# MoE expert weight stream: two-tile lookahead across chunk phases, paced ACT/DVE work, and reassigned spare buffers

A Trainium2 kernel in Tile, reviewed for correctness before it was run.

## The reference

~~~python
import math
import jax, jax.numpy as jnp
from jax import lax
import numpy as np
D_MODEL = 1024
BATCH = 1
SEQ = 256
DEPTH = 2
HEAD_DIM = D_MODEL // 16
A_HEADS = 4
B_HEADS = 4
C_HEADS = 8
C_KV_HEADS = 2
DIFF_DK = HEAD_DIM // 2
DIFF_DV = HEAD_DIM
CMP_LEN = 32
CMP_STRIDE = 16
CMP_HIDDEN = 2 * HEAD_DIM
SLC_BLOCK = 64
SLC_TOPN = 16
NSA_WINDOW = 512
SWA_WINDOW = 128
QBLK = 128
N_EXPERTS = 8
TOP_K = 2
D_FF_EXPERT = 7 * D_MODEL // 2
D_FF_DENSE = 2816
MOE_BLK = 256
PLE_DIM = 256
LN_EPS = 1e-5
NEG_INF = -1e30
FORCE_SCORE = 1e9
DN_ALPHA = (2 * DEPTH) ** 0.25
DN_BETA = (8 * DEPTH) ** -0.25
N_DENSE = (DEPTH + 1) // 2
N_MOE = DEPTH // 2
PROJ_SIZES = (A_HEADS * HEAD_DIM, 6 * HEAD_DIM, 3 * A_HEADS,
              B_HEADS * 2 * DIFF_DK, B_HEADS * 2 * DIFF_DK, B_HEADS * DIFF_DV,
              C_HEADS * HEAD_DIM, C_KV_HEADS * HEAD_DIM, C_KV_HEADS * HEAD_DIM)
N_PROJ = sum(PROJ_SIZES)
kernel_name = 'hybrid_nsa_diff_swa_moe_deepnorm'
def layer_norm(x, g, b):
    xf = x.astype(jnp.float32)
    mu = jnp.mean(xf, axis=-1, keepdims=True)
    var = jnp.mean(jnp.square(xf - mu), axis=-1, keepdims=True)
    return ((xf - mu) * lax.rsqrt(var + LN_EPS) * g + b).astype(x.dtype)
def rms_norm(x, g):
    xf = x.astype(jnp.float32)
    y = xf * lax.rsqrt(jnp.mean(jnp.square(xf), axis=-1, keepdims=True) + LN_EPS) * g
    return y.astype(x.dtype)
def masked_softmax(s, mask):
    s = jnp.where(mask, s.astype(jnp.float32), NEG_INF)
    m = jnp.max(s, axis=-1, keepdims=True)
    e = jnp.where(mask, jnp.exp(s - m), 0.0)
    return e / jnp.maximum(jnp.sum(e, axis=-1, keepdims=True), 1e-30)
def sink_softmax(s, mask, sink):
    s = jnp.where(mask, s.astype(jnp.float32), NEG_INF)
    sink = sink.astype(jnp.float32)
    m = jnp.maximum(jnp.max(s, axis=-1, keepdims=True), sink)
    e = jnp.where(mask, jnp.exp(s - m), 0.0)
    return e / (jnp.sum(e, axis=-1, keepdims=True) + jnp.exp(sink - m))
def alibi_slopes():
    n = A_HEADS + B_HEADS + C_HEADS
    s = 2.0 ** (-8.0 * jnp.arange(1, n + 1, dtype=jnp.float32) / n)
    rest = s[C_HEADS:]
    return rest[0::2], rest[1::2], s[:C_HEADS]
def band_blocks(a, n_prev):
    B, T = a.shape[:2]
    nb = T // QBLK
    pad = [(0, 0), (n_prev * QBLK, 0)] + [(0, 0)] * (a.ndim - 2)
    c = jnp.pad(a, pad).reshape(B, nb + n_prev, QBLK, *a.shape[2:])
    return jnp.concatenate([c[:, i:i + nb] for i in range(n_prev + 1)], axis=2)
def banded_attention(q, k, v, window, slopes, sinks):
    B, T, G, R, dh = q.shape
    nb = T // QBLK
    n_prev = window // QBLK
    kw = (n_prev + 1) * QBLK
    kb = band_blocks(k, n_prev)
    vb = band_blocks(v, n_prev)
    qb = q.reshape(B, nb, QBLK, G, R, dh)
    qq = jnp.arange(QBLK)[:, None]
    kk = jnp.arange(kw)[None, :]
    dist = n_prev * QBLK + qq - kk
    s_pos = (jnp.arange(nb)[:, None, None] - n_prev) * QBLK + kk[None]
    mask = (((dist >= 0) & (dist < window))[None] & (s_pos >= 0))[None, :, None, None]
    s = jnp.einsum('bnqgrd,bnkgd->bngrqk', qb, kb).astype(jnp.float32) * (dh ** -0.5)
    s = s - slopes[:, :, None, None] * dist.astype(jnp.float32)
    if sinks is None:
        p = masked_softmax(s, mask)
    else:
        p = sink_softmax(s, mask, sinks[:, :, None, None])
    o = jnp.einsum('bngrqk,bnkgd->bnqgrd', p.astype(v.dtype), vb)
    return o.reshape(B, T, G, R, dh)
def compress_blocks(kv, pos, w1, w2):
    B, T, dh = kv.shape
    n_chunk = T // CMP_STRIDE
    r = CMP_LEN // CMP_STRIDE
    n_cmp = n_chunk - r + 1
    c = kv.reshape(B, n_chunk, CMP_STRIDE, dh)
    blocks = jnp.concatenate([c[:, i:i + n_cmp] for i in range(r)], axis=2) + pos
    h = jax.nn.gelu(blocks.reshape(B, n_cmp, CMP_LEN * dh) @ w1)
    return h @ w2
def selected_attention(q, k, v, idx, slopes):
    B, T, H, dh = q.shape
    n = idx.shape[-1]
    nsl = T // SLC_BLOCK
    nq = T // QBLK
    kb = k.reshape(B, nsl, SLC_BLOCK, dh)
    vb = v.reshape(B, nsl, SLC_BLOCK, dh)
    qc = q.reshape(B, nq, QBLK, H, dh).transpose(1, 0, 2, 3, 4)
    ic = idx.reshape(B, nq, QBLK, n).transpose(1, 0, 2, 3)
    bidx = jnp.arange(B)[:, None, None]
    off = jnp.arange(SLC_BLOCK)
    def one(args):
        qj, ij, j = args
        kg = kb[bidx, ij].reshape(B, QBLK, n * SLC_BLOCK, dh)
        vg = vb[bidx, ij].reshape(B, QBLK, n * SLC_BLOCK, dh)
        s_pos = (ij[..., None] * SLC_BLOCK + off).reshape(B, QBLK, n * SLC_BLOCK)
        dist = (j * QBLK + jnp.arange(QBLK))[None, :, None] - s_pos
        s = jnp.einsum('bqhd,bqkd->bqhk', qj, kg).astype(jnp.float32) * (dh ** -0.5)
        s = s - slopes[None, None, :, None] * dist.astype(jnp.float32)[:, :, None, :]
        p = masked_softmax(s, (dist >= 0)[:, :, None, :])
        return jnp.einsum('bqhk,bqkd->bqhd', p.astype(vg.dtype), vg)
    o = lax.map(one, (qc, ic, jnp.arange(nq)))
    return o.transpose(1, 0, 2, 3, 4).reshape(B, T, H, dh)
def nsa_mixer(q, k_cmp, v_cmp, k_slc, v_slc, k_win, v_win, gates, cmp_pos, cmp_w1, cmp_w2, slopes):
    B, T, H, dh = q.shape
    kc = compress_blocks(k_cmp, cmp_pos[0], cmp_w1[0], cmp_w2[0])
    vc = compress_blocks(v_cmp, cmp_pos[1], cmp_w1[1], cmp_w2[1])
    n_cmp = kc.shape[1]
    t = jnp.arange(T)
    c_start = jnp.arange(n_cmp) * CMP_STRIDE
    dist_c = (t[:, None] - (c_start + CMP_LEN - 1)[None, :]).astype(jnp.float32)
    s_c = jnp.einsum('bthd,bnd->bthn', q, kc).astype(jnp.float32) * (dh ** -0.5)
    s_c = s_c - slopes[None, :, None] * dist_c[:, None, :]
    p_c = masked_softmax(s_c, (dist_c >= 0)[:, None, :])
    o_c = jnp.einsum('bthn,bnd->bthd', p_c.astype(vc.dtype), vc)
    nsl = T // SLC_BLOCK
    s_start = jnp.arange(nsl) * SLC_BLOCK
    overlap = jnp.clip(jnp.minimum(c_start[:, None] + CMP_LEN, s_start[None, :] + SLC_BLOCK)
                       - jnp.maximum(c_start[:, None], s_start[None, :]), 0, None).astype(jnp.float32) / CMP_LEN
    imp = jnp.einsum('bthn,nj->btj', p_c, overlap)
    t_blk = t // SLC_BLOCK
    j = jnp.arange(nsl)
    forced = (j[None] == 0) | (j[None] == t_blk[:, None]) | (j[None] == t_blk[:, None] - 1)
    future = j[None] > t_blk[:, None]
    imp = jnp.where(forced[None], FORCE_SCORE, jnp.where(future[None], -1.0, imp))
    _, idx = lax.top_k(imp, min(SLC_TOPN, nsl))
    o_s = selected_attention(q, k_slc, v_slc, idx, slopes)
    o_w = banded_attention(q[:, :, None], k_win[:, :, None], v_win[:, :, None],
                           NSA_WINDOW, slopes[None], None)[:, :, 0]
    o = gates[..., 0:1] * o_c + gates[..., 1:2] * o_s + gates[..., 2:3] * o_w
    return o.reshape(B, T, H * dh)
def diff_attention(q, k, v, lam, slopes):
    B, T, H, _, dk = q.shape
    nq = T // QBLK
    qc = q.reshape(B, nq, QBLK, H, 2, dk).transpose(1, 0, 2, 3, 4, 5)
    s_pos = jnp.arange(T)
    def one(args):
        qj, j = args
        dist = (j * QBLK + jnp.arange(QBLK))[:, None] - s_pos[None, :]
        bias = -slopes[:, None, None] * dist.astype(jnp.float32)
        s = jnp.einsum('bqhcd,bkhcd->bchqk', qj, k).astype(jnp.float32) * (dk ** -0.5) + bias
        p = masked_softmax(s, dist >= 0)
        w = p[:, 0] - lam * p[:, 1]
        return jnp.einsum('bhqk,bkhd->bqhd', w.astype(v.dtype), v)
    o = lax.map(one, (qc, jnp.arange(nq)))
    return o.transpose(1, 0, 2, 3, 4).reshape(B, T, H, -1)
def swiglu(h, wg, wu, wd):
    return (jax.nn.silu(h @ wg) * (h @ wu)) @ wd
def moe_swiglu(x, w_router, w_gate, w_up, w_down):
    B, T, D = x.shape
    n_tok = B * T
    xf = x.reshape(n_tok, D)
    logits = (xf @ w_router).astype(jnp.float32)
    top_logit, top_e = lax.top_k(logits, TOP_K)
    gate = jax.nn.softmax(top_logit, axis=-1)
    n_asg = n_tok * TOP_K
    e_flat = top_e.reshape(n_asg)
    tok_flat = jnp.arange(n_asg) // TOP_K
    g_flat = gate.reshape(n_asg)
    order = jnp.argsort(e_flat)
    e_sorted = e_flat[order]
    counts = jnp.bincount(e_flat, length=N_EXPERTS)
    padded = (counts + MOE_BLK - 1) // MOE_BLK * MOE_BLK
    pad_end = jnp.cumsum(padded)
    start = jnp.cumsum(counts) - counts
    dest = pad_end[e_sorted] - padded[e_sorted] + jnp.arange(n_asg) - start[e_sorted]
    n_blk = -(-n_asg // MOE_BLK) + N_EXPERTS
    cap = n_blk * MOE_BLK
    tok_buf = jnp.zeros((cap,), jnp.int32).at[dest].set(tok_flat[order])
    g_buf = jnp.zeros((cap,), jnp.float32).at[dest].set(g_flat[order])
    blk_e = jnp.minimum(jnp.sum(pad_end[None, :] <= (jnp.arange(n_blk) * MOE_BLK)[:, None], axis=-1),
                        N_EXPERTS - 1)
    x_buf = xf[tok_buf].reshape(n_blk, MOE_BLK, D)
    def expert_block(args):
        xb, e = args
        return swiglu(xb, w_gate[e], w_up[e], w_down[e])
    y = lax.map(expert_block, (x_buf, blk_e)).reshape(cap, D)
    out = jnp.zeros((n_tok, D), jnp.float32).at[tok_buf].add(y.astype(jnp.float32) * g_buf[:, None])
    return out.astype(x.dtype).reshape(B, T, D)
def setup_inputs(seed: int = 0) -> dict:
    key = jax.random.key(seed)
    keys = iter(jax.random.split(key, 32))
    def nrm(shape, scale):
        return jax.random.normal(next(keys), shape, jnp.float32) * scale
    D = D_MODEL
    return {
        'x': nrm((BATCH, SEQ, D), 1.0),
        'p': nrm((DEPTH, BATCH, SEQ, PLE_DIM), 1.0),
        'w_in': nrm((DEPTH, D, N_PROJ), D ** -0.5),
        'cmp_pos': nrm((DEPTH, 2, CMP_LEN, HEAD_DIM), 0.1),
        'cmp_w1': nrm((DEPTH, 2, CMP_LEN * HEAD_DIM, CMP_HIDDEN), (CMP_LEN * HEAD_DIM) ** -0.5),
        'cmp_w2': nrm((DEPTH, 2, CMP_HIDDEN, HEAD_DIM), CMP_HIDDEN ** -0.5),
        'diff_lambda': nrm((DEPTH, 4, DIFF_DK), 0.1),
        'diff_subln': 1.0 + nrm((DEPTH, DIFF_DV), 0.1),
        'sinks': nrm((DEPTH, C_HEADS), 1.0),
        'w_out': nrm((DEPTH, D, D), D ** -0.5 * DN_BETA),
        'ln1_g': 1.0 + nrm((DEPTH, D), 0.1),
        'ln1_b': nrm((DEPTH, D), 0.02),
        'ffn_w_gate': nrm((N_DENSE, D, D_FF_DENSE), D ** -0.5),
        'ffn_w_up': nrm((N_DENSE, D, D_FF_DENSE), D ** -0.5),
        'ffn_w_down': nrm((N_DENSE, D_FF_DENSE, D), D_FF_DENSE ** -0.5 * DN_BETA),
        'moe_router': nrm((N_MOE, D, N_EXPERTS), D ** -0.5),
        'moe_w_gate': nrm((N_MOE, N_EXPERTS, D, D_FF_EXPERT), D ** -0.5),
        'moe_w_up': nrm((N_MOE, N_EXPERTS, D, D_FF_EXPERT), D ** -0.5),
        'moe_w_down': nrm((N_MOE, N_EXPERTS, D_FF_EXPERT, D), D_FF_EXPERT ** -0.5 * DN_BETA),
        'ln2_g': 1.0 + nrm((DEPTH, D), 0.1),
        'ln2_b': nrm((DEPTH, D), 0.02),
        'ple_gate': nrm((DEPTH, D, D), D ** -0.5),
        'ple_proj': nrm((DEPTH, PLE_DIM, D), PLE_DIM ** -0.5 * DN_BETA),
        'ln3_g': 1.0 + nrm((DEPTH, D), 0.1),
        'ln3_b': nrm((DEPTH, D), 0.02),
    }
def reference(x, p, w_in, cmp_pos, cmp_w1, cmp_w2, diff_lambda, diff_subln, sinks, w_out,
              ln1_g, ln1_b, ffn_w_gate, ffn_w_up, ffn_w_down, moe_router, moe_w_gate, moe_w_up,
              moe_w_down, ln2_g, ln2_b, ple_gate, ple_proj, ln3_g, ln3_b):
    B, T, _ = x.shape
    slopes_a, slopes_b, slopes_c = alibi_slopes()
    offs = np.cumsum(PROJ_SIZES)[:-1].tolist()
    for i in range(DEPTH):
        proj = jnp.einsum('btd,dn->btn', x, w_in[i])
        q_a, kv_a, g_a, q_b, k_b, v_b, q_c, k_c, v_c = jnp.split(proj, offs, axis=-1)
        kv_a = kv_a.reshape(B, T, 6, HEAD_DIM)
        o_a = nsa_mixer(q_a.reshape(B, T, A_HEADS, HEAD_DIM),
                        kv_a[:, :, 0], kv_a[:, :, 1], kv_a[:, :, 2], kv_a[:, :, 3], kv_a[:, :, 4], kv_a[:, :, 5],
                        jax.nn.sigmoid(g_a).reshape(B, T, A_HEADS, 3),
                        cmp_pos[i], cmp_w1[i], cmp_w2[i], slopes_a)
        lam_init = 0.8 - 0.6 * math.exp(-0.3 * i)
        dl = diff_lambda[i].astype(jnp.float32)
        lam = jnp.exp(jnp.sum(dl[0] * dl[1])) - jnp.exp(jnp.sum(dl[2] * dl[3])) + lam_init
        o_b = diff_attention(q_b.reshape(B, T, B_HEADS, 2, DIFF_DK), k_b.reshape(B, T, B_HEADS, 2, DIFF_DK),
                             v_b.reshape(B, T, B_HEADS, DIFF_DV), lam, slopes_b)
        o_b = rms_norm(o_b, diff_subln[i]) * (1.0 - lam_init)
        o_c = banded_attention(q_c.reshape(B, T, C_KV_HEADS, C_HEADS // C_KV_HEADS, HEAD_DIM),
                               k_c.reshape(B, T, C_KV_HEADS, HEAD_DIM), v_c.reshape(B, T, C_KV_HEADS, HEAD_DIM),
                               SWA_WINDOW, slopes_c.reshape(C_KV_HEADS, -1), sinks[i].reshape(C_KV_HEADS, -1))
        mix = jnp.concatenate([o_a, o_b.reshape(B, T, -1), o_c.reshape(B, T, -1)], axis=-1) @ w_out[i]
        x = layer_norm(DN_ALPHA * x + mix, ln1_g[i], ln1_b[i])
        if i % 2 == 0:
            f = swiglu(x, ffn_w_gate[i // 2], ffn_w_up[i // 2], ffn_w_down[i // 2])
        else:
            f = moe_swiglu(x, moe_router[i // 2], moe_w_gate[i // 2], moe_w_up[i // 2], moe_w_down[i // 2])
        x = layer_norm(DN_ALPHA * x + f, ln2_g[i], ln2_b[i])
        e = jax.nn.sigmoid(x @ ple_gate[i]) * (p[i] @ ple_proj[i])
        x = layer_norm(DN_ALPHA * x + e, ln3_g[i], ln3_b[i])
    return x
_drawn_inputs = setup_inputs
def setup_inputs(seed=0):
    import zlib
    import numpy as np
    out = dict(_drawn_inputs(seed))
    spreads = {}
    factors = {'cmp_pos': 4.46, 'diff_lambda': 4.611}
    for name, (base, spread) in spreads.items():
        noise = np.random.default_rng([zlib.crc32(name.encode()), seed]).standard_normal(out[name].shape)
        drawn = base * np.exp(spread * noise) if base else spread * noise
        out[name] = __import__('jax').numpy.asarray(drawn.astype(out[name].dtype))
    for name, factor in factors.items():
        out[name] = (out[name] * factor).astype(out[name].dtype)
    return out
~~~

## The kernel before

This version passed the check below.

Parts that the change does not touch are left out, as marked.

~~~python
import math
from contextlib import ExitStack, contextmanager
import concourse.bass as bass
import concourse.tile as tile
from concourse import mybir
from concourse._compat import with_exitstack
F32 = mybir.dt.float32
F32R = mybir.dt.float32r
BF16 = mybir.dt.bfloat16
I32 = mybir.dt.int32
AF = mybir.ActivationFunctionType
OP = mybir.AluOpType
AX = mybir.AxisListType
DEPTH, T, D, P = 2, 256, 1024, 128
NB = T // P
KD = D // P
HD = 64
N_PROJ = 2188
D_FFN, D_EXP, N_EXP, PLE = 2816, 3584, 8, 256
FEW = 64
N_CMP = 15
ALPHA = (2 * DEPTH) ** 0.25
EPS = 1e-5
BIG = 1e30
FAR = 1e33
_S = [2.0 ** (-8.0 * i / 16) for i in range(1, 17)]
SLOPES_C, SLOPES_A, SLOPES_B = _S[:8], _S[8::2], _S[9::2]
GELU = 2.0 * math.sqrt(2.0 / math.pi)
def dram(t, offset, ap):
    return bass.AP(tensor=t.tensor, offset=t.offset + offset, ap=ap)
@with_exitstack
def tile_decoder_trunk(
    ctx: ExitStack, tc: tile.TileContext,
# ... lines 34 to 36 left out
):
    nc = tc.nc
    const = ctx.enter_context(tc.tile_pool(name="const", bufs=1))
    ring = ctx.enter_context(tc.tile_pool(name="ring", bufs=5))
    spl = ctx.enter_context(tc.tile_pool(name="spl", bufs=1))
    act = ctx.enter_context(tc.tile_pool(name="act", bufs=1))
    small = ctx.enter_context(tc.tile_pool(name="small", bufs=6))
    psum = ctx.enter_context(tc.tile_pool(name="psum", bufs=1, space=bass.MemoryType.PSUM))
    phase = {"behind": []}
    @contextmanager
    def behind(b, dve):
        with tc.issue_after(phase["behind"][b - NB]), tc.issue_after(dve):
            yield
    def open_phase(name, **extra):
        st = ExitStack()
        phase["pool"] = st.enter_context(tc.tile_pool(name=name, bufs=1))
        phase["extra"] = dict(raw=0, hi=0, lo=0, w2=4, pt=("pth", "ptl", 1)) | extra
        return st
    def ph(shape, tag, dt=F32, bufs=1):
        return phase["pool"].tile(list(shape), dt, name=tag, tag=tag, bufs=bufs)
    def x_tile():
        if "tail" not in phase:
            return act.tile([P, D], F32, name="x", tag="x", bufs=4)
        if not phase["tail"]:
            t = rotating(ring, "raw", F32)
            phase["tail"] += [t[:, D:], t[:, :D]]
        return phase["tail"].pop()
    def mbank(shape, dt=F32):
        return psum.tile(shape, dt, name="m", tag="m", bufs=4)
    def abank(shape, dt=F32):
        return psum.tile(shape, dt, name="a", tag="a", bufs=4)
    base = dict(raw=5, hi=3, lo=2)
    turn = dict(raw=0, hi=0, lo=0)
    def rotating(pool, kind, dt):
        more, views = phase["extra"][kind], phase.get(kind, [])
        k = turn[kind] % (base[kind] + more + len(views))
        turn[kind] = k + 1
        if k < base[kind]:
            return pool.tile([P, 2048], dt, name=kind, tag=kind, bufs=base[kind])
        if k >= base[kind] + more:
            return views[k - base[kind] - more]
        return ph([P, 2048], kind + "2", dt, more)
    def raw(parts, width, t=None):
        if t is None:
            t = rotating(ring, "raw", F32)
        for dst, src in parts:
            nc.sync.dma_start(dst(t[:, :width]), src)
        return t[:, :width]
    def split(hi, lo, src, eng=nc.vector):
        nc.scalar.copy(hi, src)
        return eng.tensor_sub(lo, src, hi.bitcast(F32)).ins
    def split_tile(t, eng=nc.vector, lo=None, pieces=1):
        hi = rotating(spl, "hi", F32R)
        lo = rotating(spl, "lo", F32R) if lo is None else lo
        parts = [v[:, :math.prod(t.shape[1:])] for v in (hi, lo)]
        if len(t.shape) == 3:
            parts = [v.rearrange("p (k n) -> p k n", n=t.shape[2]) for v in parts]
        for o in range(0, t.shape[1], t.shape[1] // pieces):
            s = slice(o, o + t.shape[1] // pieces)
            split(*(v[:, s] for v in parts), t[:, s], eng)
        return parts
    def load_split(parts, width):
        return split_tile(raw(parts, width))
    def mm3(o, lh, ll, rh, rl, start, stop):
        nc.tensor.matmul(o, lh, rh, start=start, stop=False)
        nc.tensor.matmul(o, ll, rh, start=False, stop=False)
        nc.tensor.matmul(o, lh, rl, start=False, stop=stop)
    def w2k(shape=(P, 512), dt=F32):
        return ph(shape, "w2", dt, bufs=phase["extra"]["w2"])
    def w_cols(w, g, c0, n=512, o=0):
        return (lambda t: t.rearrange("p (k n) -> p k n", n=512)[:, :, o:o + n],
                w[512 * g:512 * g + 512, c0:c0 + n].rearrange("(k p) n -> p k n", p=P))
    def wide(w, g, c0, n):
        r = 2048 // n * P
        return (lambda t: t.rearrange("p (k n) -> p k n", n=n),
                w[:, r * g:r * g + r, c0:c0 + n].rearrange("o (k p) n -> p (o k) n", p=P))
    def rows_of(w, r0):
        return (lambda t: t.rearrange("p (k n) -> p k n", n=D),
                w[r0:r0 + 256, :].rearrange("(k p) n -> p k n", p=P))
    def w_rows(w, r0, t=None):
        return split_tile(raw([rows_of(w, r0)], 2048, t))
    xt = []
    for b in range(NB):
        t = x_tile()
        nc.sync.dma_start(t, x[0, b * P:(b + 1) * P, :])
        xt.append(t)
    ip = ring.tile([P, 2048], F32, name="raw", tag="raw", bufs=base["raw"])[:, :P]
    nc.gpsimd.iota(ip, pattern=[[1, P]], base=0, channel_multiplier=-1, allow_small_or_imprecise_dtypes=True)
    ident = const.tile([P, P], F32, name="ident", tag="ident")
    nc.vector.tensor_scalar(ident, ip, 0.0, None, op0=OP.is_equal)
    pair = const.tile([P, HD], F32, name="pair", tag="pair")
    nc.vector.tensor_add(pair, ident[:, :HD], ident[:, HD:])
    swap = const.tile([P, P], F32, name="swap", tag="swap")
    nc.vector.tensor_copy(swap[:, :HD], ident[:, HD:])
    nc.vector.tensor_copy(swap[:, HD:], ident[:, :HD])
    before = const.tile([P, P], BF16, name="before", tag="before")
    nc.vector.tensor_scalar(before, ip, 0.0, None, op0=OP.is_gt)
    ones_b = const.tile([P, P], BF16, name="ones_b", tag="ones_b")
    nc.vector.memset(ones_b, 1.0)
    neg_half = const.tile([P, 4], F32, name="neg_half", tag="neg_half")
    nc.vector.memset(neg_half, -0.5)
    NA, NBB, NCC = 0, 4, 8
    dcmp = const.tile([P, NB, N_CMP], F32, name="dcmp", tag="dcmp")
    nc.gpsimd.iota(dcmp, pattern=[[P, NB], [-16, N_CMP]], base=-31, channel_multiplier=1,
                   allow_small_or_imprecise_dtypes=True)
    mcmp = const.tile([P, NB, N_CMP], F32, name="mcmp", tag="mcmp")
    nc.vector.tensor_scalar(mcmp, dcmp, 0.0, BIG, op0=OP.is_lt, op1=OP.mult)
    nbcmp = const.tile([P, NB, 4, N_CMP], F32, name="nbcmp", tag="nbcmp")
    for h in range(4):
        nc.vector.scalar_tensor_tensor(nbcmp[:, :, h, :], dcmp, SLOPES_A[h], mcmp, op0=OP.mult, op1=OP.add)
    any_cmp = const.tile([P, NB], F32, name="any_cmp", tag="any_cmp")
    nc.vector.tensor_scalar(any_cmp, dcmp[:, :, 0], 0.0, None, op0=OP.is_ge)
    hblk = const.tile([P, 4], F32, name="hblk", tag="hblk")
    nc.gpsimd.iota(hblk, pattern=[[-N_CMP, 4]], base=0, channel_multiplier=1, allow_small_or_imprecise_dtypes=True)
    hblk2 = const.tile([P, 4], F32, name="hblk2", tag="hblk2")
    nc.vector.tensor_scalar(hblk2, hblk, float(N_CMP), None, op0=OP.is_lt)
    nc.vector.scalar_tensor_tensor(hblk, hblk, 0.0, hblk2, op0=OP.is_ge, op1=OP.mult)
    slot_i = const.tile([P, P], F32, name="slot_i", tag="slot_i")
    nc.gpsimd.iota(slot_i, pattern=[[1, P]], base=0, channel_multiplier=0, allow_small_or_imprecise_dtypes=True)
    tie = const.tile([P, N_EXP, N_EXP], F32, name="tie", tag="tie")
# ... lines 157 to 159 left out
    kcb = const.tile([P, 2, N_CMP], F32, name="kcb", tag="kcb")
    nc.vector.memset(kcb, 0.0)
    dl = const.tile([P, DEPTH, 2, 2, 32], F32, name="dl", tag="dl")
    sk = const.tile([P, DEPTH, 8], F32, name="sk", tag="sk")
    sub = const.tile([P, DEPTH, HD], F32, name="sub", tag="sub")
    cw2 = const.tile([P, DEPTH, 2, P], F32, name="cw2", tag="cw2")
    rout = const.tile([P, KD, N_EXP], F32, name="rout", tag="rout")
# ... lines 167 to 176 left out
    nlam = const.tile([P, DEPTH], F32, name="nlam", tag="nlam")
    nsk = const.tile([P, DEPTH, 8], F32, name="nsk", tag="nsk")
    posT = const.tile([P, HD], F32, name="posT", tag="posT")
    def prep_small(pos):
        pr = small.tile([P, DEPTH, 2, 32], F32, name="pr", tag="pr", bufs=1)
        nc.vector.tensor_mul(pr, dl[:, :, :, 0, :], dl[:, :, :, 1, :])
        sm = small.tile([P, DEPTH, 2], F32, name="sm", tag="sm", bufs=1)
        nc.vector.tensor_reduce(sm, pr, axis=AX.X, op=OP.add)
        em = small.tile([P, DEPTH, 2], F32, name="em", tag="em", bufs=1)
# ... lines 186 to 195 left out
    def x_T(tag, dt):
        return act.tile([P, KD, NB, P], dt, name=tag, tag=tag, bufs=2)
    def x_Ts():
        return x_T("xh", F32R), x_T("xl", F32R)
    def of_block(xs, b):
        return tuple(t[:, :, b, :] for t in xs)
    def to_T(src, emit):
        for g in range(2):
            t = mbank([P, 4, P])
# ... lines 205 to 208 left out
        return last.ins
    def to_Ts(src, xs, b):
        xh, xl = of_block(xs, b)
        to_T(src, lambda s, t: split(xh[:, s], xl[:, s], t))
        return xh, xl
    def rescale(z, var, lnp):
        r = small.tile([P, 1], F32, name="rstd", tag="rstd", bufs=2)
# ... lines 216 to 220 left out
    def load_ln(g, bb, i):
        t = act.tile([P, 2, D], F32, name="lnp", tag="lnp", bufs=1)
# ... lines 223 to 225 left out
    def res_ln(xb, acc, lnp):
        y, z = x_tile(), x_tile()
        st = small.tile([P, 8], F32, name="st", tag="st")
# ... lines 229 to 243 left out
    def norm_of(y, lnp):
        z = x_tile()
        st = small.tile([P, 8], F32, name="st", tag="st")
        bn = small.tile([P, 2, 6], F32, name="bn", tag="bn", bufs=2)
# ... lines 248 to 256 left out
    def mixers(i, xt):
        attn = open_phase(f"attn{i}", lo=1)
        at = ph
        def win(c0, n):
            return w_in[i, :, c0:c0 + n].rearrange("(k p) n -> p k n", p=P)
        def wtile(segs):
# ... lines 263 to 291 left out
        QKC = at([P, 8, T], "QKC")
        QC, KC = QKC[:, :4], QKC[:, 4:]
        KB = act.tile([P, 8, T], F32, name="KB", tag="lnp", bufs=1)
# ... lines 295 to 297 left out
        QB = at([P, 2, T], "QB")
        V = [at([P, 512], f"V{b}") for b in range(NB)]
# ... lines 300 to 320 left out
        def steps2(cols, done):
            got = []
            def first():
                got.extend((split_tile(wtile(cols)), abank([P, 2, T])))
                proj(got[1][:, 0, :], got[0], 0)
            def second():
                proj(got[1][:, 1, :], got[0], 1)
                done(got[1])
# ... lines 329 to 393 left out
        def keys_a():
            KV = state["KV"]
            A = state["A"] = at([P, 8, T], "nb_c")
            KA = state["KA"] = A[:, :4]
# ... lines 398 to 402 left out
            BL = state["BL"] = A[:, 4:6].rearrange("p j (a b) -> p j a b", b=16)
# ... lines 404 to 418 left out
        def cmp_out():
            hrs = small.tile([16, 2, P], F32, name="hrs", tag="hrs", bufs=1)
# ... lines 421 to 424 left out
            hs = small.tile([P, 2, 16], F32, name="hs", tag="hs", bufs=1)
            nc.vector.tensor_copy(hs, ht)
            u = small.tile([P, 2, N_CMP], F32, name="u", tag="u", bufs=1)
            nc.vector.tensor_add(u, hs[:, :, 0:15], hs[:, :, 15:16].to_broadcast([P, 2, N_CMP]))
            q = small.tile([P, 2, N_CMP], F32, name="q", tag="q", bufs=1)
# ... lines 430 to 436 left out
            u4 = small.tile([P, 4, N_CMP], F32, name="u4", tag="u4", bufs=1)
# ... lines 438 to 448 left out
        class Unit:
            def __init__(self, b, maps, scores, finish, pv, keep=None, sink=None):
                self.b, self.maps, self.scores, self.finish, self.pv, self.sink = b, maps, scores, finish, pv, sink
                self.keep = keep or list(range(len(maps)))
            def exps(self):
# ... lines 454 to 456 left out
                mn = small.tile([P, 4], F32, name="mn", tag="mn")
                ls = self.ls = small.tile([P, 4], F32, name="ls", tag="ls")
# ... lines 459 to 464 left out
                if sink is not None:
                    es = self.es = small.tile([P, 4], F32, name="es", tag="es")
# ... lines 467 to 472 left out
            def norm(self):
# ... lines 474 to 477 left out
                self.finish(self.t, ls)
            def turn(self):
                b, n = self.b, len(self.keep)
                o = mbank([P, n, b + 1, P])
# ... lines 482 to 488 left out
        def cmp_maps(b):
# ... lines 490 to 492 left out
            t = small.tile([P, 4, N_CMP], F32, name="tc", tag="tc", bufs=2)
            mn = small.tile([P, 4], F32, name="mn", tag="mn")
# ... lines 495 to 498 left out
            ls = small.tile([P, 4], F32, name="ls", tag="ls")
# ... lines 500 to 505 left out
            ct = small.tile([60, P], F32, name="ct", tag="ct", bufs=2)
            nc.vector.tensor_copy(ct, tt)
            state[f"ct{b}"] = ct
        def unit_a(b, j, maps):
# ... lines 510 to 519 left out
            def pv(r):
                if j == 0 and maps[0][0] == 0:
                    state[f"OA{b}"] = mbank([P, 2, P])
                OA = state[f"OA{b}"]
# ... lines 524 to 533 left out
        def unit_c(b, heads):
            W = P * (b + 1)
# ... lines 536 to 538 left out
            def pv(r):
                if heads[0] == 0:
                    state[f"OC{b}"] = abank([P, 4, P])
                OC = state[f"OC{b}"]
# ... lines 543 to 551 left out
        def unit_b(b, maps):
# ... lines 553 to 559 left out
            def pv(r):
                if maps[0] == 0 and b == 0:
                    state["OB"] = abank([P, NB, 4, HD])
                OB = state["OB"][:, b]
# ... lines 564 to 572 left out
        def finish_b(b, OB):
            sq = at((P, 4, HD), "t", bufs=5)
            nc.scalar.activation(sq, OB, AF.Square)
            rs = small.tile([P, 4], F32, name="rs", tag="rs", bufs=2)
# ... lines 577 to 622 left out
        fill = {
            0: [qb[0]], 1: [qb[1]], 2: [kb[0]], 3: [kb[1]], 4: [kv[0]], 5: [kv[1]], 6: [keys_a, gates],
            7: [lambda: cmp_hidden(0)], 8: [lambda: cmp_hidden(1)], 9: [qa[0], cmp_out], 10: [qa[1], cmp_kv],
            11: [lambda: cmp_maps(0), lambda: out_tile(2), lambda: out_proj(2, 0)],
            12: [lambda: cmp_maps(1), lambda: out_tile(3), lambda: state.update(ln=load_ln(ln1_g, ln1_b, i))],
            13: [lambda: out_proj(3, 0)], 14: [lambda: out_tile(1), lambda: out_proj(1, 0)], 15: [lambda: out_proj(2, 1)],
            16: [lambda: out_proj(3, 1), lambda: out_tile(0)], 17: [lambda: close_block(0)], 18: [lambda: out_proj(1, 1)],
        }
        if i == DEPTH - 1:
            def ahead():
                views = free_views()
                phase["ahead"] = views, [raw([wide(moe_w_gate[0][0:1], g, 0, 1024)], 2048, views[g]) for g in range(2)]
            fill[11] = [*fill[11], ahead]
        for a in range(len(units) + 3):
            if a < len(units):
                units[a].exps()
            if 0 <= a - 1 < len(units):
                units[a - 1].norm()
            if 0 <= a - 2 < len(units):
                units[a - 2].turn()
            state.pop("late", lambda: None)()
            if 0 <= a - 3 < len(units):
                units[a - 3].pv(units[a - 3].r)
            for f in fill.get(a, []):
                f()
        close_block(1)
        attn.close()
        return res
    def h_T(h):
        n = h.shape[1] // P
        t = mbank([P, n, P])
        for k in range(n):
            nc.tensor.transpose(t[:, k, :], h[:, k * P:(k + 1) * P], ident)
        hh = ph([P, n, P], "hh", F32R, bufs=2)
        hl = ph([P, n, P], "hl", F32R, bufs=2)
        split(hh, hl, t)
        return hh, hl
    class Chunk:
        def __init__(self, x, ws, c0, n, acc, before=None, after=None):
            self.x_of, self.ws, self.c0, self.n, self.acc_of = x, ws, c0, n, acc
            self.before, self.after, self.loaded = before, after, {}
        def load(self, got, first, second):
            for g in range(4):
                t = got.pop(0) if got else raw([wide(self.ws()[0], g, self.c0, self.n)], 2048)
                with behind(1 if g else 0, second if g else first):
                    self.loaded[0, g] = split_tile(t)
        def columns(self, kind):
            ps = [mbank([P, 512]) for _ in range(self.n // 512)]
            nk = 2048 // self.n
            for g in range(KD // nk):
                w = self.loaded.get((kind, g)) or load_split([wide(self.ws()[kind], g, self.c0, self.n)], 2048)
                for n, t in enumerate(ps):
                    for k in range(nk):
                        s = slice(self.n * k + 512 * n, self.n * k + 512 * n + 512)
                        self.mm(t, self.x, nk * g + k, w, s, g + k == 0, nk * g + k == KD - 1)
            return ps
        def gate(self):
            if self.before:
                self.before()
            self.x = self.x_of()
            self.have_gate(self.columns(0))
        def up(self):
            self.have_up(self.columns(1))
        def down(self):
            acc = self.acc_of()
            for g in range(self.n // 256):
                r = self.c0 + 256 * g
                w = load_split([(rows_of(self.ws()[2][0], 0)[0],
                                 self.ws()[2][:, r:r + 256, :].rearrange("o (k p) n -> p (o k) n", p=P))], 2048)
                for k in range(2):
                    for n in range(2):
                        s = slice(D * k + 512 * n, D * k + 512 * n + 512)
                        self.mm(acc[n], self.ht, 2 * g + k, w, s, r + k == 0, r + 256 == D_EXP and k == 1)
            if self.after:
                self.after()
    class Many(Chunk):
        def mm(self, o, x, k, w, s, start, stop):
            mm3(o, x[0][:, k, :], x[1][:, k, :], w[0][:, s], w[1][:, s], start, stop)
        def have_gate(self, ps):
            self.h = []
            for t in ps:
                self.h.append(w2k())
                nc.scalar.activation(self.h[-1], t, AF.Silu)
        def have_up(self, ps):
            for h, t in zip(self.h, ps):
                nc.vector.tensor_mul(h, h, t)
        def turn(self):
            self.ht = [ph([P, self.n // P, P], tag, F32R) for tag in ("hh", "hl")]
            for j, h in enumerate(self.h):
                t = mbank([P, 4, P])
                for k in range(4):
                    nc.tensor.transpose(t[:, k, :], h[:, k * P:(k + 1) * P], ident)
                split(*(v[:, 4 * j:4 * j + 4] for v in self.ht), t)
        def fold(self):
            pass
    class Few(Chunk):
        def mm(self, o, x, k, w, s, start, stop):
            nc.tensor.matmul(o, x[:, k, :], w[0][:, s], start=start, stop=False)
            nc.tensor.matmul(o, x[:, k, :], w[1][:, s], start=False, stop=stop)
        def copied(self, ps):
            hs = []
            for t in ps:
                hs.append(w2k())
                nc.scalar.copy(hs[-1], t)
            return hs
        def have_gate(self, ps):
            self.g = self.copied(ps)
        def have_up(self, ps):
            self.u = self.copied(ps)
        def sums_T(self, hs):
            t = mbank([P, self.n // P, FEW])
            for j in range(self.n // P):
                nc.tensor.matmul(t[:, j, :], hs[j // 4][:, j % 4 * P:j % 4 * P + P], pair, start=True, stop=True)
            return t
        def fold(self):
            self.h = ph([P, self.n // P, FEW], "hl")
            nc.scalar.activation(self.h, self.sums_T(self.g), AF.Silu)
        def turn(self):
            nc.vector.tensor_mul(self.h, self.h, self.sums_T(self.u))
            self.ht = ph([P, self.n // P, P], "hh", F32R)
            split(self.ht[:, :, :FEW], self.ht[:, :, FEW:], self.h)
    def run_chunks(chunks):
        prev = None
        for ch in [*chunks, None]:
            if ch:
                ch.gate()
            if prev:
                prev.turn()
            if ch:
                ch.up()
            if prev:
                prev.down()
            if ch:
                ch.fold()
            prev = ch
    def lagged(gens, lag):
        live, n = list(gens), 0
        while any(live):
            for b, g in enumerate(live):
                if g and n >= b * lag:
                    try:
                        next(g)
                    except StopIteration:
                        live[b] = None
            n += 1
    class Shared:
        def __init__(self):
            self.made = {}
        def get(self, key, make):
            if key not in self.made:
                self.made[key] = make()
            return self.made[key]
    def ffn_stream(b, x, xs, accs, tiles):
        wg, wu, wd = ffn_w_gate[0], ffn_w_up[0], ffn_w_down[0]
        xh, xl = xs
        nch = -(-D_FFN // 512)
        def up(kind, c, t):
            for g in range(2):
                def make():
                    if 512 * c + 512 <= D_FFN:
                        return load_split([w_cols(wg if kind == "g" else wu, g, 512 * c)], 2048)
                    return load_split([w_cols(wg, g, 512 * c, 256, 0), w_cols(wu, g, 512 * c, 256, 256)], 2048)
                hi, lo = tiles.get((kind, c, g), make)
                for k in range(4):
                    s = slice(512 * k, 512 * k + 512)
                    mm3(t, xh[:, 4 * g + k, :], xl[:, 4 * g + k, :], hi[:, s], lo[:, s], g + k == 0, g == 1 and k == 3)
                if g == 0:
                    yield
        h = None
        for c in range(nch + 1):
            if c < nch:
                n = min(512, D_FFN - 512 * c)
                t = mbank([P, 512])
                yield from up("g", c, t)
                h_new = w2k((P, n))
                nc.scalar.activation(h_new, t[:, :n], AF.Silu)
                yield
            if h is not None:
                ht = h_T(h)
# ... lines 802 to 819 left out
            h = h_new
    def ple_stream(i, b, x, xs, pp, tiles, lnp, res):
        def ple_tile(g):
            t = raw([rows_of(ple_gate[i], 256 * g)], 2048)
            return split_tile(t, lo=rotating(ring, "raw", F32R) if g >= 2 else None)
        accs = [abank([P, 512]) for _ in range(2)]
        for g, n in [(g, n) for g in range(4) for n in range(2)]:
            hi, lo = tiles.get(("p", g), lambda: ple_tile(g))
            for k in range(2):
                s = slice(D * k + 512 * n, D * k + 512 * n + 512)
                mm3(accs[n], xs[0][:, 2 * g + k, :], xs[1][:, 2 * g + k, :], hi[:, s], lo[:, s],
                    g == 0 and k == 0, g == 3 and k == 1)
            if n == 1 and g < 3:
                yield
        es = []
        for n in range(2):
            t = w2k()
            nc.scalar.activation(t, accs[n], AF.Sigmoid)
            nc.vector.tensor_mul(t, t, pp[b][:, 512 * n:512 * n + 512])
            es.append(t)
        res[b] = res_ln(x, es, lnp())
    def ffn_ple(i, xt):
        fctx = open_phase(f"ffn{i}", hi=2, lo=2)
        lnp2, lnp3 = load_ln(ln2_g, ln2_b, i), []
        tiles, pp, res = Shared(), [], [None, None]
        xf, xp = x_Ts(), []
        def ln3():
            if not lnp3:
                lnp3.append(load_ln(ln3_g, ln3_b, i))
            return lnp3[0]
        def stream(b):
            x = xt[b]
            accs = [abank([P, 512]) for _ in range(2)]
            yield from ffn_stream(b, x, to_Ts(x, xf, b), accs, tiles)
            if not pp:
                pp.extend(ple_pre(i, mbank))
            x = res_ln(x, accs, lnp2)
            if not xp:
                xp.append(x_Ts())
            yield from ple_stream(i, b, x, to_Ts(x, xp[0], b), pp, tiles, ln3, res)
        lagged([stream(b) for b in range(NB)], 2)
        fctx.close()
        return res
    def moe_ple(i, xt):
        wg, wu, wd = moe_w_gate[0], moe_w_up[0], moe_w_down[0]
        mctx = open_phase("moe", hi=1, lo=2, pt=("pth", "ptl", 2))
        mt = ph
        phase["raw"], got = phase.pop("ahead")
        phase["raw"].append(act.tile([P, 2048], F32, name="lnp", tag="lnp", bufs=1))
        turn["raw"] = 0
        L = mt([P, NB, N_EXP], "L")
        rk = mt([P, NB, N_EXP], "rk")
        selb = mt([P, NB, 2 * N_EXP], "selb", BF16)[:, :, :N_EXP]
        slot = mt([P, NB, N_EXP], "slot")
        for b in range(NB):
            xf = mt([P, KD, P], "pp", bufs=2)
            took = []
            def take_T(s, t):
                took.append((nc.scalar.copy if s.start else nc.vector.tensor_copy)(xf[:, s], t).ins)
            turned = to_T(xt[b], take_T)
            t = mbank([P, N_EXP])
            for k in range(KD):
                routed = nc.tensor.matmul(t, xf[:, k], rout[:, k, :], start=(k == 0), stop=(k == KD - 1))
            logits = nc.scalar.copy(L[:, b, :], t)
        for b in range(NB):
            li = L[:, b, :, None].to_broadcast([P, N_EXP, N_EXP])
# ... lines 886 to 896 left out
            t = mbank([P, N_EXP])
            with tc.issue_after(routed.ins):
                for bb in range(b):
                    nc.tensor.matmul(t, ones_b, selb[:, bb], start=(bb == 0), stop=False)
                nc.tensor.matmul(t, before, selb[:, b], start=(b == 0), stop=True)
            nc.vector.tensor_add(slot[:, b], t, off)
        xe = x_Ts()
        def few(e):
            return e % 2 == 1
        def gather(e, slots):
            oh = mt([P, NB, P], "oh", bufs=2)
            n = FEW if few(e) else P
            for b in range(NB):
                phase["picked"] = nc.vector.tensor_scalar(
                    oh[:, b, :].rearrange("p (s n) -> p s n", n=n), slot_i[:, None, :n].to_broadcast([P, P // n, n]),
                    slots[:, b, e:e + 1], None, op0=OP.is_equal).ins
            xh, xl = of_block(xe, e % 2)
            ts = [mbank([P, 4, n]) for _ in range(2)]
# ... lines 915 to 933 left out
        G = mt([P, NB, N_EXP], "G")
# ... lines 935 to 993 left out
            in_order(Gs[:, b], G[:, b])
            nc.vector.tensor_add(over[:, b], slot[:, b], lack)
        f = []
        for b in range(NB):
            t = x_tile()
            with tc.issue_after(logits.ins):
                nc.scalar.activation(t, xt[b], AF.Copy, scale=ALPHA)
            f.append(t)
        def take(e, acc):
            yh, yl, _ = state[e]
            for n in range(2):
                s = slice(4 * n, 4 * n + 4)
                last = split(yh[:, s], yl[:, s], acc[n].rearrange("p (k n) -> p k n", n=P))
            return last
        def give(e, b):
            yh, yl, ohT = state[e]
            for n in range(2):
                s = slice(512 * n, 512 * n + 512)
                t = abank([P, 512])
                for k, y in enumerate((yh, yl)):
                    nc.tensor.matmul(t, ohT[:, b, :], y[:, 4 * n:4 * n + 4], start=(k == 0), stop=(k == 1))
                nc.vector.scalar_tensor_tensor(f[b][:, s], t, Gs[:, b, e:e + 1], f[b][:, s], op0=OP.mult, op1=OP.add)
        def finish(e, acc):
            with tc.issue_after(take(e, acc)):
                give(e, 0)
                if e < N_EXP - 1:
                    give(e, 1)
                    state.pop(e)
        chunks, cols = [], [(0, 1024), (1024, 1024), (2048, 1024), (3072, 512)]
        for e in range(N_EXP):
            acc, ws = [], []
            def weights(e=e, ws=ws):
                if not ws:
                    if e == 0:
                        k = 0
                        ws.extend(w[0:1] for w in (wg, wu, wd))
                    else:
                        k = nc.values_load(which_i[0:1, e:e + 1], engines=[mybir.EngineType.SP], min_val=0, max_val=N_EXP - 1)
                        ws.extend(w[bass.ds(k, 1)] for w in (wg, wu, wd))
                return ws
            def sums(acc=acc):
                if not acc:
                    acc.extend(abank([P, 512]) for _ in range(2))
                return acc
            for c, (c0, n) in enumerate(cols):
                chunks.append((Few if few(e) else Many)(
                    lambda e=e: state[e][0] if few(e) else state[e][:2], weights, c0, n, sums,
                    before=(lambda e=e: state.update({e + 1: gather(e + 1, slots)})) if c == 2 and e + 1 < N_EXP else None,
                    after=(lambda e=e, acc=acc: finish(e, acc)) if c == len(cols) - 1 else None))
        chunks[0].load(got, took[0], picked)
        run_chunks(chunks)
        lnp2 = load_ln(ln2_g, ln2_b, i)
        def embed(b, xs, xps, tiles, lnp):
            y, z = x_tile(), x_tile()
            st = small.tile([P, 8], F32, name="st", tag="st")
            bn = small.tile([P, 4, 6], F32, name="bn4", tag="bn4", bufs=2)
            cols = [(0, 512), (512, 512)] if b == 0 else [(0, 512), (512, 256), (768, 256)]
            accs = [abank([P, w]) for _, w in cols]
            for g, n in [(g, n) for g in range(4) for n in range(2)] if b == 0 else [(g, n) for n in range(3) for g in range(4)]:
                (hi, _, lo), (c0, w) = tiles[g], cols[n]
                for k in range(2):
                    s = slice(D * k + c0, D * k + c0 + w)
                    mm3(accs[n], xps[b][0][:, 2 * g + k, :], xps[b][1][:, 2 * g + k, :], hi[:, s], lo[:, s],
                        g + k == 0, g == 3 and k == 1)
            yield
            for (c0, w), acc in zip(cols, accs):
                t, s = w2k((P, w)), slice(c0, c0 + w)
                nc.scalar.activation(t, acc, AF.Sigmoid)
                nc.vector.tensor_mul(t, t, pp[b][:, s])
                nc.vector.scalar_tensor_tensor(y[:, s], xs[b][:, s], ALPHA, t, op0=OP.mult, op1=OP.add)
                for c in range(c0, c0 + w, 256):
                    nc.vector.bn_stats(bn[:, c // 256, :], y[:, c:c + 256])
            nc.vector.bn_aggr(st[:, 1:3], bn)
            nc.vector.tensor_scalar(st[:, 3:4], st[:, 2:3], EPS, None, op0=OP.add)
            nc.vector.tensor_scalar(st[:, 0:1], st[:, 1:2], -1.0, None, op0=OP.mult)
            nc.gpsimd.tensor_tensor(st[:, 4:5], st[:, 3:4], neg_half[:, 0:1], op=OP.pow)
            for n in range(2):
                s = slice(512 * n, 512 * n + 512)
                nc.vector.scalar_tensor_tensor(z[:, s], y[:, s], st[:, 0:1], lnp[:, 0, s], op0=OP.add, op1=OP.mult)
            for n in range(2):
                s = slice(512 * n, 512 * n + 512)
                nc.vector.scalar_tensor_tensor(z[:, s], z[:, s], st[:, 4:5], lnp[:, 1, s], op0=OP.mult, op1=OP.add)
                nc.sync.dma_start(out[0, b * P:(b + 1) * P, s], z[:, s])
        def tail(lnp2, before=None):
            xs, xps = [], []
            phase["tail"], phase["raw"], tiles = [], [], []
            for g in range(4):
                t = raw([rows_of(ple_gate[i], 256 * g)], 2048)
                hi = rotating(spl, "hi", F32R)
                nc.scalar.copy(hi, t)
                tiles.append((hi, t, rotating(spl, "lo", F32R)))
            def low(g):
                hi, t, lo = tiles[g]
                return nc.vector.tensor_sub(lo, t, hi.bitcast(F32)).ins
            low(0)
            xp = x_Ts()
            xs.append(norm_of(f[0], lnp2))
            with tc.issue_after(phase["norm"]):
                xps.append(to_Ts(xs[0], xp, 0))
                for g in range(1, 4):
                    last = low(g)
            with tc.issue_after(last):
                if before:
                    before()
                xs.append(norm_of(f[1], lnp2))
            lnp3 = load_ln(ln3_g, ln3_b, i)
            ple = [embed(b, xs, xps, tiles, lnp3) for b in range(NB)]
            next(ple[0])
            xps.append(to_Ts(xs[1], xp, 1))
            for b in range(NB):
                for _ in ple[b]:
                    pass
        tail(lnp2, lambda: give(N_EXP - 1, 1))
        full = nc.values_load(most_i[0:1, 0:1], min_val=0, max_val=T + P)
        with tc.If(full > P):
            for more in range(2):
                with tc.For_i(0, N_EXP, 1) as e:
                    def rows(w, r0, n, c0, m):
                        k = n // P
                        return raw([(lambda t: t.rearrange("p (k n) -> p k n", n=m),
                                     w[bass.ds(e, 1), r0:r0 + n, c0:c0 + m].rearrange("o (k p) n -> p (o k) n", p=P))],
                                   k * m).rearrange("p (k n) -> p k n", n=m)
                    oh = ph([P, NB, P], "oh", bufs=2)
                    sl = small.tile([P, NB, 1], F32, name="sl", tag="sl", bufs=1)
                    ge = small.tile([P, NB, 1], F32, name="ge", tag="ge", bufs=1)
# ... lines 1119 to 1170 left out
        mctx.close()
    def ple_pre(i, bank, behind=None):
        hi, lo = w_rows(ple_proj[i], 0)
        res = []
# ... lines 1175 to 1194 left out
_INS = ['x', 'p', 'w_in', 'cmp_pos', 'cmp_w1', 'cmp_w2', 'diff_lambda', 'diff_subln', 'sinks', 'w_out', 'ln1_g',
        'ln1_b', 'ffn_w_gate', 'ffn_w_up', 'ffn_w_down', 'moe_router', 'moe_w_gate', 'moe_w_up', 'moe_w_down',
        'ln2_g', 'ln2_b', 'ple_gate', 'ple_proj', 'ln3_g', 'ln3_b']
_OUTS = [((1, 256, 1024), 'float32')]
def kernel(**inputs):
# ... lines 1200 to 1206 left out
    for name in _INS:
        a = _np.ascontiguousarray(inputs[name])
        arrays[f"in_{name}_dram"] = a
        args.append(nc.dram_tensor(f"in_{name}_dram", a.shape, _mybir.dt.from_np(a.dtype), kind="ExternalInput").ap())
    for i, (shape, dtype) in enumerate(_OUTS):
        dt = _mybir.dt.from_np(_np.dtype(dtype))
        args.append(nc.dram_tensor(f"out_{i}_dram", shape, dt, kind="ExternalOutput").ap())
# ... lines 1214 to 1219 left out
~~~

## The change

The MoE weight tiles are put into one ordered list covering gate, up and down of every chunk. Each tile is loaded and split into hi and lo two tiles before its matmuls are emitted, so TensorE should not wait at phase boundaries. The ScalarE and VectorE work of the activations, transposes and folds between matmul groups is queued behind the newest splits with `tc.issue_after`, so it does not delay the weight supply. To give the lookahead room, one spare raw view becomes a fifth hi slot and the `lnp` buffer becomes a fifth lo slot.

~~~diff
--- before.py
+++ after.py
@@ -17,8 +17,9 @@
 HD = 64
 N_PROJ = 2188
 D_FFN, D_EXP, N_EXP, PLE = 2816, 3584, 8, 256
 FEW = 64
+AHEAD = 2
 N_CMP = 15
 ALPHA = (2 * DEPTH) ** 0.25
 EPS = 1e-5
 BIG = 1e30
@@ -82,19 +83,18 @@
         for dst, src in parts:
             nc.sync.dma_start(dst(t[:, :width]), src)
         return t[:, :width]
     def split(hi, lo, src, eng=nc.vector):
-        nc.scalar.copy(hi, src)
-        return eng.tensor_sub(lo, src, hi.bitcast(F32)).ins
+        return nc.scalar.copy(hi, src).ins, eng.tensor_sub(lo, src, hi.bitcast(F32)).ins
     def split_tile(t, eng=nc.vector, lo=None, pieces=1):
         hi = rotating(spl, "hi", F32R)
         lo = rotating(spl, "lo", F32R) if lo is None else lo
         parts = [v[:, :math.prod(t.shape[1:])] for v in (hi, lo)]
         if len(t.shape) == 3:
             parts = [v.rearrange("p (k n) -> p k n", n=t.shape[2]) for v in parts]
         for o in range(0, t.shape[1], t.shape[1] // pieces):
             s = slice(o, o + t.shape[1] // pieces)
-            split(*(v[:, s] for v in parts), t[:, s], eng)
+            phase["split"] = split(*(v[:, s] for v in parts), t[:, s], eng)
         return parts
     def load_split(parts, width):
         return split_tile(raw(parts, width))
     def mm3(o, lh, ll, rh, rl, start, stop):
@@ -659,19 +659,20 @@
         return hh, hl
     class Chunk:
         def __init__(self, x, ws, c0, n, acc, before=None, after=None):
             self.x_of, self.ws, self.c0, self.n, self.acc_of = x, ws, c0, n, acc
-            self.before, self.after, self.loaded = before, after, {}
-        def load(self, got, first, second):
-            for g in range(4):
-                t = got.pop(0) if got else raw([wide(self.ws()[0], g, self.c0, self.n)], 2048)
-                with behind(1 if g else 0, second if g else first):
-                    self.loaded[0, g] = split_tile(t)
+            self.before, self.after = before, after
+        def parts(self, kind):
+            if kind < 2:
+                return [lambda g=g: [wide(self.ws()[kind], g, self.c0, self.n)] for g in range(KD * self.n // 2048)]
+            return [lambda r=r: [(rows_of(self.ws()[2][0], 0)[0],
+                                  self.ws()[2][:, r:r + 256, :].rearrange("o (k p) n -> p (o k) n", p=P))]
+                    for r in range(self.c0, self.c0 + self.n, 256)]
         def columns(self, kind):
             ps = [mbank([P, 512]) for _ in range(self.n // 512)]
             nk = 2048 // self.n
             for g in range(KD // nk):
-                w = self.loaded.get((kind, g)) or load_split([wide(self.ws()[kind], g, self.c0, self.n)], 2048)
+                w = self.tiles.next()
                 for n, t in enumerate(ps):
                     for k in range(nk):
                         s = slice(self.n * k + 512 * n, self.n * k + 512 * n + 512)
                         self.mm(t, self.x, nk * g + k, w, s, g + k == 0, nk * g + k == KD - 1)
@@ -679,23 +680,40 @@
         def gate(self):
             if self.before:
                 self.before()
             self.x = self.x_of()
-            self.have_gate(self.columns(0))
+            ps = self.columns(0)
+            with self.tiles.paced():
+                self.have_gate(ps)
         def up(self):
-            self.have_up(self.columns(1))
+            ps = self.columns(1)
+            with self.tiles.paced():
+                self.have_up(ps)
         def down(self):
             acc = self.acc_of()
             for g in range(self.n // 256):
                 r = self.c0 + 256 * g
-                w = load_split([(rows_of(self.ws()[2][0], 0)[0],
-                                 self.ws()[2][:, r:r + 256, :].rearrange("o (k p) n -> p (o k) n", p=P))], 2048)
+                w = self.tiles.next()
                 for k in range(2):
                     for n in range(2):
                         s = slice(D * k + 512 * n, D * k + 512 * n + 512)
                         self.mm(acc[n], self.ht, 2 * g + k, w, s, r + k == 0, r + 256 == D_EXP and k == 1)
             if self.after:
-                self.after()
+                with self.tiles.paced():
+                    self.after()
+    class Tiles:
+        def __init__(self, parts, made):
+            self.parts, self.made, self.n = parts, made, 0
+        def next(self):
+            while len(self.made) < min(self.n + 1 + AHEAD, len(self.parts)):
+                w = load_split(self.parts[len(self.made)](), 2048)
+                self.made.append((w, *phase["split"]))
+            self.n += 1
+            return self.made[self.n - 1][0]
+        @contextmanager
+        def paced(self):
+            with tc.issue_after(self.made[-1][1]), tc.issue_after(self.made[-2][2]):
+                yield
     class Many(Chunk):
         def mm(self, o, x, k, w, s, start, stop):
             mm3(o, x[0][:, k, :], x[1][:, k, :], w[0][:, s], w[1][:, s], start, stop)
         def have_gate(self, ps):
@@ -740,22 +758,27 @@
         def turn(self):
             nc.vector.tensor_mul(self.h, self.h, self.sums_T(self.u))
             self.ht = ph([P, self.n // P, P], "hh", F32R)
             split(self.ht[:, :, :FEW], self.ht[:, :, FEW:], self.h)
-    def run_chunks(chunks):
-        prev = None
-        for ch in [*chunks, None]:
+    def run_chunks(chunks, made):
+        parts = []
+        for prev, ch in zip([None, *chunks], [*chunks, None]):
+            parts += [*(ch.parts(0) + ch.parts(1) if ch else []), *(prev.parts(2) if prev else [])]
+        tiles = Tiles(parts, made)
+        for prev, ch in zip([None, *chunks], [*chunks, None]):
             if ch:
+                ch.tiles = tiles
                 ch.gate()
             if prev:
-                prev.turn()
+                with tiles.paced():
+                    prev.turn()
             if ch:
                 ch.up()
             if prev:
                 prev.down()
             if ch:
-                ch.fold()
-            prev = ch
+                with tiles.paced():
+                    ch.fold()
     def lagged(gens, lag):
         live, n = list(gens), 0
         while any(live):
             for b, g in enumerate(live):
@@ -864,9 +887,8 @@
         wg, wu, wd = moe_w_gate[0], moe_w_up[0], moe_w_down[0]
         mctx = open_phase("moe", hi=1, lo=2, pt=("pth", "ptl", 2))
         mt = ph
         phase["raw"], got = phase.pop("ahead")
-        phase["raw"].append(act.tile([P, 2048], F32, name="lnp", tag="lnp", bufs=1))
         turn["raw"] = 0
         L = mt([P, NB, N_EXP], "L")
         rk = mt([P, NB, N_EXP], "rk")
         selb = mt([P, NB, 2 * N_EXP], "selb", BF16)[:, :, :N_EXP]
@@ -1002,9 +1024,9 @@
         def take(e, acc):
             yh, yl, _ = state[e]
             for n in range(2):
                 s = slice(4 * n, 4 * n + 4)
-                last = split(yh[:, s], yl[:, s], acc[n].rearrange("p (k n) -> p k n", n=P))
+                last = split(yh[:, s], yl[:, s], acc[n].rearrange("p (k n) -> p k n", n=P))[1]
             return last
         def give(e, b):
             yh, yl, ohT = state[e]
             for n in range(2):
@@ -1039,10 +1061,17 @@
                 chunks.append((Few if few(e) else Many)(
                     lambda e=e: state[e][0] if few(e) else state[e][:2], weights, c0, n, sums,
                     before=(lambda e=e: state.update({e + 1: gather(e + 1, slots)})) if c == 2 and e + 1 < N_EXP else None,
                     after=(lambda e=e, acc=acc: finish(e, acc)) if c == len(cols) - 1 else None))
-        chunks[0].load(got, took[0], picked)
-        run_chunks(chunks)
+        made = []
+        for g, load in enumerate(chunks[0].parts(0)):
+            t = got.pop(0) if got else raw(load(), 2048)
+            with behind(1 if g else 0, picked if g else took[0]):
+                made.append((split_tile(t), *phase["split"]))
+        phase["raw"] = phase["raw"][1:2]
+        phase["hi"] = [x_T("xl", F32R).rearrange("p k b n -> p (k b n)")]
+        phase["lo"] = [act.tile([P, 2048], F32R, name="lnp", tag="lnp", bufs=1)]
+        run_chunks(chunks, made)
         lnp2 = load_ln(ln2_g, ln2_b, i)
         def embed(b, xs, xps, tiles, lnp):
             y, z = x_tile(), x_tile()
             st = small.tile([P, 8], F32, name="st", tag="st")
@@ -1075,9 +1104,10 @@
                 nc.vector.scalar_tensor_tensor(z[:, s], z[:, s], st[:, 4:5], lnp[:, 1, s], op0=OP.mult, op1=OP.add)
                 nc.sync.dma_start(out[0, b * P:(b + 1) * P, s], z[:, s])
         def tail(lnp2, before=None):
             xs, xps = [], []
-            phase["tail"], phase["raw"], tiles = [], [], []
+            phase["tail"], tiles = [], []
+            phase["raw"], phase["hi"], phase["lo"] = [], [], []
             for g in range(4):
                 t = raw([rows_of(ple_gate[i], 256 * g)], 2048)
                 hi = rotating(spl, "hi", F32R)
                 nc.scalar.copy(hi, t)
~~~

## The check

The check is the build for the chip, then a run in the instruction-level simulator with its race detector on. The run must end, and the outputs must be finite and agree with the reference within bounds. The ways it can end:

A. it passes
B. a data race: two accesses to the same memory (SBUF, PSUM or DRAM) that nothing orders, a PSUM bank conflict among them
C. a semaphore race: a wait that different increments can meet, or an increment or clear that is not ordered with a wait and can change what the wait sees
D. deadlock or hang: instructions wait on each other for ever, whether the build finds the cycle, the simulator stops, or the run times out
E. NaN or inf turns up in an output or on the way
F. wrong values: finite, but they differ from the reference by more than the check allows
G. a read of memory that was never written or still holds another tile's data, or an access out of bounds
H. the build refuses the kernel: no space, an operand or instruction that the hardware rules do not allow, or a check of the builder such as low-precision accumulation
I. the chip stops the program with an error

## The review, before the run

**Spare-slot reassignment (least trusted).** `phase["hi"] = [x_T("xl", F32R)...]` adds a tile to tag `xl`, which has `bufs=2`.
- Live `xl` tiles are `xe`'s low half, held until the last expert, plus whichever view `free_views()` made there.
- `phase["raw"] = phase["raw"][1:2]` drops view 0 and keeps view 1.
- If view 0 is the `xl` one, its last reader is the split of tile 0, already emitted. Its slot is then free for the hi view.
- If view 1 were the `xl` one, it would stay a raw buffer throughout `run_chunks`. The new tile could then never get a slot, and the build would report a deadlock.
- `free_views` is not shown. Pairing index 0 with `xl` looks deliberate, since `[:1]` would be the natural slice otherwise.

**`lnp`.** The raw view that used to take it is removed, and one F32R tile replaces it. `load_ln(ln2_g...)` comes after `run_chunks`, so its DMA waits for the last matmul that reads that tile. Safe.

**hi and lo rotation.**
- Initially there are 3+1 hi and 2+2 lo slots, and `made` fills all four of each. After that there are five of each.
- `next()` for tile n loads up to n+2. Its first new load is tile 4, at n=2, after the matmuls of tiles 0 and 1 are emitted.
- Tile m takes storage last held by tile m-4 at the change of modulus and m-5 later. The readers of both are emitted before the load of m.
- Starting turns 1 to 4 were tried for the pool, `hi2`/`lo2` and view slots. None needs a tile with a later reader.
- A view is one long-lived tile, so its WAR and RAW edges come from access tracking in emission order, which is correct here.

**raw rotation.** Five pool slots plus one view. Each raw tile is consumed by the split emitted right after its load. Both `got` tiles are popped and split before the view list is cut.

**Order and count of tiles.**
- `parts` appends `ch.parts(0)`, `ch.parts(1)`, then `prev.parts(2)`. The run consumes `gate`, `up`, then `prev.down`.
- Width 1024 gives 4+4+4 tiles and width 512 gives 2+2+2, so 42 per expert and 336 in all.
- `KD * self.n // 2048` equals `KD // nk`. The end is clamped by `len(self.parts)`. The four preloaded tiles match chunk 0's gate tiles.

**Dynamic expert index.** `ws()` runs inside lazy lambdas, so `values_load` is emitted at most two tiles earlier than before. `which_i` exists before `run_chunks`, and at most two experts' indices overlap, as before.

**Pacing.** `issue_after(self.made[-1][1])` is a ScalarE copy and `issue_after(self.made[-2][2])` a VectorE subtract. Both are emitted before the paced block. The copy of the newest tile waits only for its DMA and for matmuls of a tile already consumed. Every edge points backwards in emission order, so no cycle forms as long as the slot waits point backwards too.

**`split` now returns a pair.** `take` indexes `[1]`. `split_tile` stores the pair, and tuple evaluation runs `split_tile` before reading `phase["split"]`. The visible `to_Ts`, `h_T` and `turn` ignore the result. A use in omitted code could break the build, but nothing shown suggests one.

**PSUM.** No new bank is used. `mbank` and `abank` order is unchanged, and one 512-column fp32 output still fits the 2 KiB bank that the Trainium skill's "PSUM — Partial Sum Buffer" gives. Start and stop flags still follow `g + k` and `r + k`.

**Tail and fallback.** `tail` clears all three view lists. Any four consecutive turns modulo 4 cover the 3+1 and 2+2 slots. `xp` can take the hi view's slot once the experts end, even if the overflow path still uses `xe`.

**Space, layout, numerics.** No pool grows. `x_T` flattens to 8·2·128 = 2048 elements, the width a split needs. Both added buffers are declared F32R and fully written before matmuls read them. The arithmetic and its order within each accumulation are unchanged.

Chances: A 79%, B 2%, C 1%, D 10%, E 1%, F 2%, G 2%, H 3%, I 0%.
Forecast: A.

## The result

The version passed the check. It also gave the right result on a Trainium2 chip.

## Which parts matter

Each of these was run through the same check:

- the change without its part at lines 756 to 868 (from `ch.fold()`) of the kernel before: passed the check

## Why

**The tile order matches its consumers.** `parts` is built as `ch.parts(0) + ch.parts(1)` and then `prev.parts(2)`, over the same zipped pairs that the loop walks as `ch.gate()`, `ch.up()`, `prev.down()`.

A 1024-wide chunk takes 4+4+4 tiles and the 512-wide chunk 2+2+2. That is 42 per expert and 336 in all. Putting the down parts before the up parts would have handed `columns(1)` down-projection rows, finite but wrong (not run).

**Lookahead against storage.** In call n, `while len(self.made) < min(self.n + 1 + AHEAD, len(self.parts))` loads up to tile n+2. Tile m is therefore split after the matmuls of tiles up to m-3 are emitted.

- The preloaded tiles 0 to 3 rotate modulo 4. Afterwards hi and lo have five entries each.
- Let tile 0 have turn index s modulo 4. For s = 1, tiles 4, 5 and 6 reuse the entries of tiles 0, 1 and 2, tile 7 takes the view, and tile 8 reuses tile 3's entry at distance 5.
- For s = 0, tile 4 takes the view and every reuse is at distance 5.
- For s = 2 and s = 3, the distances are again only 4 and 5.

No overwritten entry has a later-emitted reader. A view is one tile object written again and again, so its contents follow emission order. With `AHEAD = 5`, tile m would be written into a view before the matmuls of tile m-5 were emitted, and those would read the newer weights (not run).

**Pacing.** When a paced block opens, `self.made[-1][1]` and `self.made[-2][2]` are already emitted. The newest copy needs its load and the end of the matmuls of a tile four or five earlier, also already emitted; a view's first write needs its slot instead. Every pacing edge therefore points backward in code order.

The run without lines 756 to 868 keeps `ch.fold()` unpaced, and it passes. Pacing that fold is not needed to pass the check. The other paced blocks were not tested apart.

**The `lnp` buffer.** It has `bufs=1`. In code order the lo view is written during `run_chunks`, then `load_ln(ln2_g, ln2_b, i)` takes the slot, then `tail` runs.

`phase["raw"], phase["hi"], phase["lo"] = [], [], []` ends the view's use before the ple tiles are split. Without the clearing, four lo tiles modulo 5 would hit the view from four of the five starting turns. The `lnp2` load, earlier in code, would wait for the view's last readers, the matmuls in `embed`. Those need `norm_of(f[0], lnp2)`. That is a cycle (not run).

The same partial run also keeps the old F32 `lnp` view in `phase["raw"]`. `phase["raw"] = phase["raw"][1:2]` drops it. Unless omitted lines load more raw tiles, the two visible raw loads before that take turns 0 and 1, below the five pool entries, so it is never written and holds no slot. That run passed, so removing that line is not what makes the version correct.

**The `xl` buffer.** Tag `xl` has two slots, and `xe` holds one. The new hi view needs the other. The build finished, so that slot does become free. The shown lines do not say which buffer each raw view occupies.

**The pair from `split`.** `take` adds `[1]`, so `tc.issue_after(take(e, acc))` still receives one instruction. In `made.append((split_tile(t), *phase["split"]))`, `split_tile` runs before the pair is unpacked.

**Not settled.** Nothing shown says whether the test inputs enter the branch `tc.If(full > P)`, nor which starting turns hi and lo actually had.

## On a chip

A simulator pass does not cover real engine and DMA timing; here a Trainium2 run also gave the right result, so what stays open is other timings and other inputs, the branch `tc.If(full > P)` among them if the test does not enter it. The edges from `tc.issue_after` only fix issue order. Data ordering still rests on Tile's semaphores, and the Trainium skill's "VectorE: DVE Perf Modes" says that program order alone does not make a same-engine read-after-write safe on VectorE.

## The review in hindsight

The forecast of a pass was right. The deciding step was the slot count: "Tile m takes storage last held by tile m-4 at the change of modulus and m-5 later. The readers of both are emitted before the load of m." That count, with the tile order and the backward-pointing pacing edges, closes the main ways to fail.

Two arguments were thinner than they read. For tag `xl` the review leaned on "Pairing index 0 with `xl` looks deliberate". That is a guess about intent rather than a line of code. It did name the place least trusted and kept D at 10%, and the finished build settled it.

For `lnp` it said that the `load_ln` DMA "waits for the last matmul that reads that tile. Safe." That rests on `tail` emptying `phase["lo"]`, since without it the ple tiles would use the view from four of the five starting turns. The review mentions the clearing later but does not connect the two.

## What to carry to other kernels

When loads are moved ahead of their consumers, write down for each new tile which earlier tile had its storage and whether that tile's readers are already emitted. Do it for every starting turn and across any change in the number of slots. When a long-lived buffer is lent to a rotation, find the line that takes it back, and check that the rotation does not use it again in code after its original owner claims the slot. A part of a change that looks essential may be neutral: here pacing the fold and removing the `lnp` raw view could both be left out together, and the check still passed.
